# A change to a kernel

A Trainium2 kernel in raw Bass. Each change is traced through the code before it is run; then its result is given, and at the end why.

## The inputs

From the reference program:

~~~python
D_MODEL = 1024
BATCH = 1
SEQ = 256
DEPTH = 1
FOURIER_GROUPS = 4
FOURIER_GROUP_DIM = 128
D_FOURIER = FOURIER_GROUPS * FOURIER_GROUP_DIM
D_CONV = D_MODEL
CONV_WIDTH = 3
N_BRANCHES = 2
D_IN_PROJ = D_FOURIER + 3 * D_CONV + N_BRANCHES * D_MODEL
N_EXPERTS = 16
EC_CAPACITY = 2
D_EXPERT = 2048
N_MOD = 6
RMS_EPS = 1e-6
PLE_DIM = 256
EPS = 1e-6
LRU_WIDTH = 1024
LRU_BLOCKS = 8
LRU_BLOCK = LRU_WIDTH // LRU_BLOCKS
LRU_CONV = 4
LRU_C = 8.0
N_HEADS = 8
HEAD_DIM = 128
N_KV_HEADS = 2
GROUP = N_HEADS // N_KV_HEADS
ATTN_WIDTH = N_HEADS * HEAD_DIM
KV_WIDTH = N_KV_HEADS * HEAD_DIM
IDX_HEADS = 8
IDX_DIM = 64
TOPK_MAX = 256
Q_BLOCK = 128
N_BUCKETS = 32
MAX_DISTANCE = 128
D_FF = 3072
FFN_CONV = 3
IN_SPLITS = (LRU_WIDTH, LRU_WIDTH, ATTN_WIDTH, KV_WIDTH, KV_WIDTH,
             IDX_HEADS * IDX_DIM, IDX_DIM, IDX_HEADS, D_MODEL, D_MODEL)
IN_WIDTH = sum(IN_SPLITS)
DEPTH_3 = 2
N_MIXERS = 3
HEAD_DIM_3 = 64
N_HEADS_3 = D_MODEL // HEAD_DIM_3
D_FF_3 = 2816
def setup_inputs(seed=0):
    out = dict(first_inputs(seed))
    for name, value in second_inputs(seed + 1).items():
        if name != "x":
            out[name + "_2"] = value
    for name, value in third_inputs(seed + 2).items():
        if name != "x":
            out[name + "_3"] = value
    return out
def setup_inputs(seed=0):
    import zlib
    import numpy as np
    out = dict(_drawn_inputs(seed))
    spreads = {}
    factors = {'g_norm_mix': 3.415,
     'b_gate': 7.129,
     'g_norm_moe': 4.852,
     'b_router': 8.0,
     'lru_conv_b_2': 3.728,
     'lru_ba_2': 8.0,
     'lru_bx_2': 8.0,
     'q_norm_2': 7.429,
     'k_norm_2': 7.9,
     'ffn_conv_b_2': 8.0,
     'ple_norm_2': 6.779,
     'ffn1_norm_3': 8.0,
     'mix_norm_3': 8.0,
     'ffn2_norm_3': 8.0,
     'nsa_ck_pe_3': 8.0,
     'swa_sinks_3': 166.33,
     'final_norm_3': 186.408,
     'nsa_cv_pe_3': 8.0}
    for name, (base, spread) in spreads.items():
        noise = np.random.default_rng([zlib.crc32(name.encode()), seed]).standard_normal(out[name].shape)
        drawn = base * np.exp(spread * noise) if base else spread * noise
        out[name] = jnp.asarray(drawn.astype(out[name].dtype))
    for name, factor in factors.items():
        out[name] = (out[name] * factor).astype(out[name].dtype)
    return out
~~~

## The kernel

This version passes the check below. Parts that the changes do not touch are left out, as marked.

~~~python
from contextlib import ExitStack
import numpy as np
import concourse.bass as bass
from concourse import mybir
T, D = 256, 1024
P = 128
TT, DC = T // P, D // P
EPS = 1e-6
NEG = -1e30
NE, CAP, DE = 16, 32, 2048
F2, F3 = 3072, 2816
NSLOT, SLAB = 3, 4096
# ... lines 13 to 53 left out
    at, where, cols = 0, {}, []
# ... lines 55 to 76 left out
def row_inputs(v):
# ... lines 78 to 80 left out
    at, where, rows = 0, {}, []
# ... lines 82 to 95 left out
    def add(self, name, kinds, frees=(), times=1, split=0):
        self.split0[name], self.split_body[name] = self.splits, split
        self.splits += split * times
        for k in range(times):
            self.split_end += [self.batches + k * len(kinds) + f + 1 for f in frees[:split]]
        self.batch0[name], self.work0[name], self.slab0[name] = self.batches, self.works, self.slabs
        self.kinds[name], self.times[name] = kinds, times
        self.slab0_body[name] = len(frees)
        for k in range(times):
            self.slab_end += [self.batches + k * len(kinds) + f + 1 for f in frees]
        self.batches += times * len(kinds)
        self.works += times * kinds.count("W")
        self.slabs += times * len(frees)
# ... lines 109 to 112 left out
def nsa_at(m, part, i=0):
# ... lines 114 to 119 left out
def pv2_at(m, part, d=0):
# ... lines 121 to 123 left out
def swa_at(m, part, i=0):
    if part == "scores":
        return swa_at(m - 2, "first")
    if part == "out":
        return swa_at(m + 1, "first") + (0 if m == 7 else 3 if m < 5 else 2)
    if part == "turned":
# ... lines 130 to 136 left out
MOD_COLS = (range(16), range(8, 16), range(8))
MOD_AFTER = {1: 1, 6: 2}
def make_plan():
    p = Plan()
# ... lines 141 to 150 stand in the diff
    p.add("conv_out", "WWWW", [1, 3], split=2)
    p.add("w_o0", "A", [0], split=1)
    p.add("w_o1", "A", [5], split=1)
    p.add("norm1a", "WW")
# ... lines 155 to 157 left out
    p.add("norm1b", "WW")
    p.add("router", "WW")
# ... lines 160 to 163 left out
    p.add("gather0", "WW")
    cells = "A" * 3 + "W"
    one = cells + cells + "W" + "WW" + "WW" + cells + "A"
# ... lines 167 to 222 left out
def network(nc, dram, out, const_at, col_at, row_at):
# ... lines 224 to 229 left out
    def sb(name, shape):
        return ctx.enter_context(nc.sbuf_tensor(name, shape, fp32))
    twins = {}
    def twinned(name, shape):
        with nc.sbuf_tensor(name, shape, fp32) as plain:
            pass
        twins[name] = ctx.enter_context(nc.sbuf_tensor(f"{name}_r", shape, fp32r))
        return plain
    def sem(name):
        return ctx.enter_context(nc.semaphore(name))
# ... lines 240 to 242 left out
    ring = [twinned(f"ring{i}", [P, SLAB]) for i in range(NSLOT)]
    consts = sb("consts", [P, n_const])
    cols = sb("cols", [P, n_col])
    rows = sb("rows", [P, n_row])
    x = sb("x", [P, TT, D])
    XA, A56 = twinned("XA", [P, 4096]), twinned("A56", [P, 4096])
    xn = XA[:, 0:2048].rearrange("p (t d) -> p t d", t=TT)
# ... lines 250 to 252 left out
    HT = twinned("HT", [P, 4096])
    hT = HT[:, 2048:4096].rearrange("p (c t) -> p c t", t=T)
    AB, AC = twinned("AB", [P, 4096]), twinned("AC", [P, 4096])
    A3, A4 = (twinned(f"A{i}", [P, 2048]) for i in (3, 4))
    XB = twinned("XB", [P, 4096])
    A0, mod_acc = XB[:, 0:2048], XB[:, 2048:4096]
    twins["A0"] = twins["XB"][:, 0:2048]
    A = [A0, AC[:, 0:2048], AC[:, 2048:4096], A3, A4, A56[:, 0:2048], A56[:, 2048:4096], HT[:, 0:2048],
# ... lines 261 to 264 left out
    g_w_high = twins["AC"][:, 3584:3968].rearrange("p (k n) -> p k n", n=48)
    g_w_low = twins["w_nsa_gate"]
# ... lines 267 to 270 left out
    ones = sb("ones", [P, P])
    ones_mean = sb("ones_mean", [P, P])
    diag = sb("diag", [P, TT, P])
# ... lines 274 to 280 left out
    def const(name, shape=None, **k):
        at, n = const_at[name]
        v = consts[:, at:at + n]
        return v.rearrange(shape, **k) if shape else v
# ... lines 285 to 287 left out
        at, n = row_at[name]
# ... lines 289 to 294 left out
    ident = const("ident")
# ... lines 296 to 298 left out
    ss, ms, rstd = narrow(2), narrow(2), narrow(2)
    ss4, rstd_half = narrow(4), narrow(2)
    sg4, ms4, rstd4 = narrow(4), narrow(4), narrow(4)
    c_act = narrow(8)
# ... lines 303 to 305 left out
    uf = A[0][:, 0:1024].rearrange("p (t n) -> p t n", t=TT)
    dft_v = A[1][:, :].rearrange("p (g n) -> p g n", g=4)
# ... lines 308 to 354 left out
    h_high, h_low = h_both[:, 0, :, :], h_both[:, 1, :, :]
    u_high, u_low = fm(twins["AB"][:, 0:2048]), fm(twins["AC"][:, 0:2048])
    h2_high, h2_low = fm(twins["AB"][:, 0:2048]), fm(twins["AB"][:, 2048:4096])
    hid_high = twins["A8"][:, 0:1536].rearrange("p (f t) -> p f t", t=T)
    hid_low = twins["A0"][:, 0:1536].rearrange("p (f t) -> p f t", t=T)
    y_high, y_low = (twins["A0"][:, at:at + 1024].rearrange("p (g t) -> p g t", g=4) for at in (0, 1024))
# ... lines 361 to 363 left out
    def halves(name, s):
        pieces = split_areas(name, s)
        if len(pieces) == 1:
            at, area = pieces[0]
            n = area.shape[1] // 2
            pieces = [(at, area[:, 0:n]), (at + n, area[:, n:2 * n])]
        return pieces
# ... lines 371 to 455 left out
    bank_pair = [ctx.enter_context(nc.psum_tensor(f"bank_pair{i}", [P, 1024], fp32)) for i in range(2)]
    bank = [pair[:, at:at + 512] for pair in bank_pair for at in (0, 512)]
    bank += [ctx.enter_context(nc.psum_tensor(f"bank{i}", [P, 512], fp32)) for i in range(4, 8)]
    acc = [[bank[0], bank[1]], [bank[2], bank[3]]]
    products_done = sem("products_done")
    bank_copied = [sem(f"bank_copied{i}") for i in range(4)]
    slab_loaded = [sem(f"slab_loaded{i}") for i in range(NSLOT)]
# ... lines 463 to 468 stand in the diff
    ident_loaded = sem("ident_loaded")
    tables_loaded = sem("tables_loaded")
    fills_done = sem("fills_done")
    own = {"dve": sem("dve_own")}
    def filled(eng, name, i, it=0):
        eng.wait_ge(products_done, plan.done(name, i) + it * len(plan.kinds[name]))
# ... lines 475 to 481 stand in the diff
    def mod_chunk(eng, n):
        eng.wait_ge(mod_loaded[MOD_CELLS[n]], 16 * MOD_CELLS[:n + 1].count(MOD_CELLS[n]))
        return A[MOD_CELLS[n]]
    def work_bank(name, i):
        return bank[4 + plan.work(name, i) % 4]
    def copied(eng, name, i, it=0):
        w = plan.work(name, i)
        eng.wait_ge(bank_copied[w % 4], w // 4 + 1 + it * (plan.kinds[name].count("W") // 4))
    def frees(ins, name, i):
        return ins.then_inc(bank_copied[plan.work(name, i) % 4], 1)
    class Chain:
        def __init__(self, eng, which):
            self.eng, self.sem, self.n, self.off = eng, own[which], 0, 0
        def __call__(self, ins):
            ins.then_inc(self.sem, 1)
            self.n += 1
            self.eng.wait_ge(self.sem, self.n + self.off)
    def wide(a, dim, n):
        shape = list(a.shape)
        assert shape[dim] == 1
        shape[dim] = n
        return a.broadcast_to(shape)
    names = ("c_act_ready", "mod_added", "mod_ready", "x_new", "squares_done", "mean_ready", "rstd_ready",
             "xn_ready", "conv_ready", "z_ready", "logit_ready", "exp_ready", "prob_ready", "mask_ready",
             "zeroed", "sel_ready", "sel_prob_ready", "xe_ready", "w_scaled", "slots_ready", "e_y_ready", "rows_out", "bias_in",
             "lam_exp_in", "lam_exp_out", "sp_ready", "gate_rows", "ua_ready", "tanh_done", "decay_done", "mult_in",
             "mult_out", "scan_done", "lru_ready", "qk_ready", "relu_used", "att_in", "att_exp",
# ... lines 509 to 515 stand in the diff
    N_INPUTS, N_FILLS = 16 * 9, 4
    R_NORMS = [2, 4, 6, 7, 8, 9, 10, 11]
    def x_parts(k, n):
        return 4 * (k - 1) + n if k <= 2 else 8 + 4 * (k - 4) + n
    def squares_upto(k):
        return (2, 6, 14)[k] if k <= 2 else 14 + 4 * (k - 3)
    def norm_no(k):
        return k + 1 if k <= 2 else k
# ... lines 524 to 531 left out
    def cell_ready(eng, i, pair, m=0):
        if m == 1 or m == 2:
            eng.wait_ge(early_loaded[m - 1], 16)
        if m == 1:
            return XB
        eng.wait_ge(cell_loaded[i % NCELL], 48 * pair + 16 * (i // NCELL + 1))
        return cell[i % NCELL]
    dft_seq = const("dft_seq", "p (t n) -> p t n", t=TT)
    block = ctx.enter_context(nc.Block())
    @block.sync
    def _(sp):
        def k_rows(w, c0, n):
            return w[:, c0:c0 + n].rearrange("(k p) n -> p k n", p=P)
        def two_halves(slot, src, n):
            dst = ring[slot][:, 0:8 * n].rearrange("p (k n) -> p k n", k=8)
            return [(dst[:, 4 * a:4 * a + 4, :], src[:, 4 * a:4 * a + 4, :]) for a in range(2)]
        def row_block(slot, w, r0, n):
            dst = ring[slot][:, 0:n * D].rearrange("p (k n) -> p k n", k=n)
# ... lines 550 to 552 left out
        def row_block_at(slot, w, r0, n):
            dst = ring[slot][:, 0:n * D].rearrange("p (k n) -> p k n", k=n)
# ... lines 555 to 557 left out
        def gate_up(slot, w, f0, width):
            dst = ring[slot][:, :].rearrange("p (k n) -> p k n", k=8)
# ... lines 560 to 562 left out
        def load(name, s, halves, it=0, after=None):
# ... lines 564 to 567 left out
            if n >= NSLOT:
                sp.wait_ge(products_done, (plan.slab_end[n - NSLOT] if after is None else after))
            for dst, src in halves:
                sp.dma_start(dst, src).then_inc(slab_loaded[n % NSLOT], 16)
        def slot(name, s):
            return (plan.slab0[name] + s) % NSLOT
        def dense(name, w, n_slabs, c0=0):
            for s in range(n_slabs):
                load(name, s, two_halves(slot(name, s), k_rows(w, c0 + 512 * s, 512), 512))
        def loop(name, slab):
# ... lines 578 to 580 left out
            with sp.Fori(1, plan.times[name]) as it:
                for s in range(body):
                    n = plan.slab0[name] + body + s
                    load(name, s, slab(s, it), after=plan.slab_end[n - NSLOT] + (it - 1) * len(plan.kinds[name]))
        def modulation(*chunks):
            for n in chunks:
                before = [i for i in range(n) if MOD_CELLS[i] == MOD_CELLS[n]]
                if before:
                    sp.wait_ge(S["mod_added"], before[-1] + 1)
                if n == MOD_CELLS.index(1, DC):
                    sp.wait_ge(products_done, plan.done("dft_b", 1))
                g, k = n // DC, n % DC
                sp.dma_start(A[MOD_CELLS[n]][:, :], dram("w_ada")[k * P:(k + 1) * P, 2048 * g:2048 * g + 2048])\
# ... lines 594 to 600 stand in the diff
            modulation(*chunks_after.get(s, ()))
        load("fourier_out", 0, row_block(slot("fourier_out", 0), dram("w_fourier"), 0, 4))
        load("conv_out", 0, two_halves(slot("conv_out", 0), k_rows(dram("w_conv_out"), 0, 512), 512))
        w_gate_e, w_up_e, w_down_e = dram("w_gate_e"), dram("w_up_e"), dram("w_down_e")
        def expert_cell(i, pair, half=False):
            j, e = i % 12, 2 * pair + i // 12
            if j < 8:
                w = w_gate_e if j < 4 else w_up_e
                src = w[bass.ds(e * D + (j % 4) * 256, 256), :]
# ... lines 610 to 613 left out
            sp.dma_start(cell[i % NCELL][:, at:4096], src[:, at:4096]).then_inc(cell_loaded[i % NCELL], 16)
        def early_cells():
            src = w_down_e[NE * DE - DE:NE * DE - DE + 1024, :].rearrange("(c p k) n -> p c (k n)", c=2, p=P)
            sp.wait_ge(products_done, plan.done("maskT", 0))
            sp.dma_start(XB[:, :], src[:, 0, :]).then_inc(early_loaded[0], 16)
            sp.wait_ge(S["gate_rows"], 2)
            sp.dma_start(late_down, src[:, 1, 0:2048]).then_inc(early_loaded[1], 16)
# ... lines 621 to 627 left out
        for i in range(NCELL):
            if i == 0:
                sp.wait_ge(products_done, plan.done("conv_out", 3))
            if i == 1:
                sp.wait_ge(S["z_ready"], 4)
            if i in (3, 5):
                sp.wait_ge(products_done, plan.done("w_o0" if i == 3 else "w_o1b", 0))
            if i == 7:
                sp.wait_ge(products_done, plan.done("router", 1))
            expert_cell(i, 0)
        early_cells()
        for i in range(NCELL, 24):
            sp.wait_ge(products_done, cell_used(i, 0))
            expert_cell(i, 0)
        with sp.Fori(1, NE // 2 - 1) as pair:
            for i in range(24):
                sp.wait_ge(products_done, cell_used(i, pair))
                expert_cell(i, pair)
        last0 = plan.batch0["experts_last"]
        for i in range(24):
            if i == EARLY:
                continue
            sp.wait_ge(products_done, cell_used(i, NE // 2 - 1) if i < NCELL
# ... lines 651 to 715 left out
    def _(pe):
        mm = nc.tensor.matmul
        def open_bank(name, i, it=0):
            w = plan.work(name, i)
            if w >= 4:
                pe.wait_ge(bank_copied[w % 4], w // 4 + it * (plan.kinds[name].count("W") // 4))
            return bank[4 + w % 4]
        def slab(name, s, it=0):
            return loaded(pe, name, s, it)
        def split_slab(name, s, it=0):
# ... lines 726 to 729 left out
            def at(c, n):
                if c >= second and not whole:
                    whole.append(pe.wait_ge(S["low_ready"], 2 * number))
                start, area = [a for a in areas if a[0] <= c][-1]
                return area[:, c - start:c - start + n], low[:, c:c + n]
            return at
        def mm3(out_, lhs, rhs, start, stop):
            mm(out_, lhs[0], rhs[0], start=start, stop=False, skip_group_check=True)
            mm(out_, lhs[0], rhs[1], start=False, stop=False, skip_group_check=True)
            return mm(out_, lhs[1], rhs[0], start=False, stop=stop, skip_group_check=True)
        def h_parts(k, at=0, n=T):
            return h_high[:, k, at:at + n], h_low[:, k, at:at + n]
        def batch(ins):
            ins.then_inc(products_done, 1)
        def all_copied(name, idx):
            for i in idx:
                copied(pe, name, i)
# ... lines 747 to 770 left out
        def fresh(k):
            def parts(c, at=0, n=T):
                if c % 2:
                    copied(pe, NORMS[k], c // 2)
                else:
                    pe.wait_ge(S["low_norm"], 4 * split_norm(k) + c // 2 + 1)
                return h_parts(c, at, n)
            return parts
        def rstd_row(k):
            pe.wait_ge(S["r_diag"], R_NORMS.index(k) + 1)
            mm(bank[0][:, 0:T], ones[:, :], diag[:, :, :].rearrange("p t j -> p (t j)"), start=True, stop=True)\
                .then_inc(S["r_summed"], 1)
        def feature_major(name, b0, s, src, n_k, n_f=4, stride=512, c0=0, ready=None, behind=None,
                          batches=None):
# ... lines 785 to 820 left out
        def to_acc3(name, s, high, low, h=None, ts=range(TT), ready=None):
            w = split_slab(name, s)
            for t in ts:
                tile = slice(t * P, (t + 1) * P)
                for k in range(DC):
                    if ready and t == ts[0]:
                        ready(k)
                    last = mm3(acc[t][s if h is None else h][:, :], (high[:, k, tile], low[:, k, tile]), w(512 * k, 512),
# ... lines 829 to 831 left out
        def modulation_sum(g):
            pe.wait_ge(S["mod_added"], DC * (g + 1))
            b = open_bank(f"mod{g}", 0)
            for j in MOD_COLS[g]:
                chunk = paired_chunk(mod_acc, j) if g else mod_acc[:, j * P:(j + 1) * P]
                last = mm(b[:, j:j + 1], chunk, ones[:, 0:1], start=True, stop=True)
            batch(last)
# ... lines 839 to 871 stand in the diff
        feature_major3("fourier_out", 0, 0, lambda k: (y_high[:, k, :], y_low[:, k, :]), 4, n_f=8, stride=D)
        pe.wait_ge(S["conv_ready"], 1)
        for s in range(2):
# ... lines 875 to 884 left out
        for k in range(DC):
            last = mm(b[:, 0:NE], ones[:, :], w_shifted[:, k, :], start=(k == 0), stop=(k == DC - 1))
# ... lines 887 to 908 left out
        pe.wait_ge(S["xT_first"], 2)
# ... lines 910 to 915 left out
        pe.wait_ge(S["squares_done"], squares_upto(1))
# ... lines 917 to 1015 left out
        def h2_parts(k, at=0, n=T):
# ... lines 1017 to 1128 left out
        def gate_up_tile(name, i, w, j, it=0, parts=h_parts):
# ... lines 1130 to 1136 left out
        def gate_up_wide(name, i, w, j, it=0, parts=None):
# ... lines 1138 to 1414 left out
    def _(act):
        run = nc.scalar.activation
        def copy_out(name, i, dst, n=512, scale=1.0, rows_=P, it=0):
            filled(act, name, i, it)
            frees(run(dst, work_bank(name, i)[0:rows_, 0:n], ACT.Copy, scale=scale), name, i)
        def squares(k):
            for t in range(TT):
                run(junk[:, t, :], x[:, t, :], ACT.Square, accum_out=ss[:, t:t + 1]).then_inc(S["squares_done"], 1)
        def part_squares(k, h):
            for t in range(TT):
                p = TT * h + t
                act.wait_ge(S["x_new"], x_parts(k, p + 1))
                run(acc[t][h][:, :], x[:, t, 512 * h:512 * h + 512], ACT.Square, scale=D ** -0.5,
                    accum_out=ss4[:, p:p + 1]).then_inc(S["squares_done"], 1)
        def raw_norm(k, name, gain):
            part_squares(k, 0)
            for g in range(4):
                filled(act, name, g)
                for c in range(2):
                    i = 2 * g + c
                    ins = run(h_high[:, i, :], work_bank(name, g)[:, c * T:(c + 1) * T], ACT.Identity,
                              scale=gain[:, i:i + 1])
                ins.then_inc(S["high_norm"], 1)
            part_squares(k, 1)
        def copy_rstd_row(k):
            n = R_NORMS.index(k)
            act.wait_ge(S["r_summed"], n + 1)
            run(r_row[:, :], bank[0][:, 0:T], ACT.Copy).then_inc(S["r_row_ready"], 1)
        def high(name, s, it=0):
            j = split_number(name, s) - 1
            if plan.times[name] == 1 and j >= 2 and not name.startswith("ffn") \
                    and name not in ("attn_out", "w_out2", "nsa_kv0"):
                act.wait_ge(products_done, plan.split_end[j - 2])
            w = loaded(act, name, s, it)
            for at, area in halves(name, s):
                run(area[:, :], w[:, at:at + area.shape[1]], ACT.Copy).then_inc(S["high_ready"], 1)
        def two(name, i, fn):
# ... lines 1452 to 1455 left out
        def rotate(i, bank_, scale=1.0):
            if i > 1:
                act.wait_ge(S["rope_ready"], i - 1)
            for q in range(4):
                to, at = 32 * q, 32 * (q ^ 1)
                ins = run(tmp[i % 2][to:to + 32, :], bank_[at:at + 32, :], ACT.Copy, scale=scale)
            ins.then_inc(S["rope_moved"], 1)
        act.wait_ge(cols_loaded, 16)
        act.wait_ge(fills_done, N_FILLS)
# ... lines 1465 to 1489 stand in the diff
            else:
                high("fourier_out", 0)
            if s == 2:
                act.wait_ge(S["masks16_ready"], 2)
            if s in (0, 6, 8):
                act.wait_ge(S["mod_added"], {0: 9, 6: 23, 8: 24}[s])
            for half in range(2):
                if s < 4:
                    at = 4 * (s % 2) + 2 * half
                    dst = (f_v, f_b)[s // 2][:, at:at + 2, :]
                    copy_out(f"in{s}", half, dst.rearrange("p g t -> p (g t)"))
                if s >= 6:
                    i = 2 * (s - 6) + half
# ... lines 1503 to 1508 stand in the diff
        high("w_o1", 0)
        part_squares(1, 0)
        for g in range(2):
            copy_out("norm1a", g, xT[:, 2 * g:2 * g + 2, :].rearrange("p c t -> p (c t)"))
        for t in range(TT):
            act.wait_ge(S["x_new"], x_parts(1, 3 + t))
            run(acc[t][1][:, :], x[:, t, 512:D], ACT.Square, scale=D ** -0.5,
                accum_out=ss4[:, 2 + t:3 + t]).then_inc(S["squares_done"], 1)
            if t == 0:
                filled(act, "norm1b0", 0)
                for g in range(2):
                    run(xT[:, 4 + 2 * g:6 + 2 * g, 0:P],
                        work_bank("norm1b", g)[:, :].rearrange("p (c t) -> p c t", c=2)[:, :, 0:P], ACT.Copy)\
                        .then_inc(S["xT_first"], 1)
# ... lines 1523 to 1539 left out
        for h in range(2):
            for t in range(TT):
                p = TT * h + t
                act.wait_ge(S["x_new"], x_parts(2, p + 1))
                part = slice(512 * h, 512 * h + 512)
                for dst, src, total in ((acc[t][h][:, :], acc[t][h][:, :], ss4),
                                        (junk[:, t, part], x[:, t, part], sg4)):
                    run(dst, src, ACT.Square, scale=D ** -0.5,
                        accum_out=total[:, p:p + 1]).then_inc(S["squares_done"], 1)
        copy_rstd_row(2)
        for i in range(4):
            two_ = slice(2 * i, 2 * i + 2)
            act.wait_ge(S["h_scaled"], i + 1)
            run(h2_high[:, two_, :], hT[:, two_, :], ACT.Copy).then_inc(S["h2_high"], 1)
# ... lines 1554 to 1579 left out
        def ri(i):
            dst, bias = ((l_a, "lru_ba_2"), (l_i, "lru_bx_2"))[i // 4]
# ... lines 1582 to 1696 left out
        def ffn3(n, k, before=None, i=0):
# ... lines 1698 to 1719 left out
        for b in range(2):
# ... lines 1721 to 1726 left out
            for t in range(TT):
                ins = run(v3[:, b, t, :], work_bank("nsa_kv12", 2 * b + 1)[:, t * T:(t + 1) * T], ACT.Identity,
                          scale=rstd[:, t:t + 1])
# ... lines 1730 to 1765 left out
        for m in range(8):
# ... lines 1767 to 1778 left out
            run(o_high[:, m, :], work_bank("nsa_heads", nsa_at(m, "out"))[:, 0:T], ACT.Copy).then_inc(S["o_high"], 1)
# ... lines 1780 to 1788 left out
        act.wait_ge(S["rstd_ready"], norm_no(10))
        for t in range(TT):
            ins = run(v4[:, t, :], work_bank("swa_kv", 0)[:, T + t * P:T + (t + 1) * P], ACT.Identity,
                      scale=rstd[:, t:t + 1])
# ... lines 1793 to 1799 left out
        def swa_high(m):
            filled(act, "swa_heads", swa_at(m, "out"))
            run(o_high[:, m, :], work_bank("swa_heads", swa_at(m, "out"))[:, 0:T], ACT.Copy).then_inc(S["o_high"], 1)
        for i in range(4):
# ... lines 1804 to 1806 left out
            copy_out("swa_q", Q_AT["swa_q"][i], q3[:, 2 * i:2 * i + 2, :].rearrange("p g t -> p (g t)"),
                     scale=64 ** -0.5)
# ... lines 1809 to 1823 left out
    def _(pool):
        pool.dma_start(cols[:, :], dram("cols")).then_inc(cols_loaded, 16)
        fills = [(ones[:, :], 1.0), (ones_mean[:, :], 1.0 / P),
                 (neg_half[:, :], -0.5), (eps_col[:, :], EPS)]
        assert len(fills) == N_FILLS
        for dst, v in fills:
            nc.gpsimd.memset(dst, v).then_inc(fills_done, 1)
        mod_chunk(pool, 1)
        pool.dma_start(x[:, :, :], dram("x").rearrange("(t p) d -> p t d", p=P)).then_inc(x_loaded, 16)
        pool.dma_start(consts[:, 0:P], dram("consts")[:, 0:P]).then_inc(ident_loaded, 16)
        pool.wait_ge(fills_done, N_FILLS)
        def rsqrt(k):
            pool.wait_ge(S["mean_ready"], norm_no(k))
            dst, src = (rstd4, ms4) if k == 2 else (rstd, ms)
# ... lines 1838 to 1844 stand in the diff
                 (w_router[:, :, :].rearrange("p (c q) n -> p c q n", q=2), dram("w_router").rearrange("(c p q) n -> p c q n", p=P, q=2)),
                 (w_kiwi[:, :, :], dram("w_in_2")[:, 4096:4168].rearrange("(k p) n -> p k n", p=P)),
                 (w_nsa_gate[:, :, :], dram("nsa_w_in_3")[:, 2560:2608].rearrange("(k p) n -> p k n", p=P)),
                 (ck_w2[:, :], dram("nsa_ck_w2_3")), (cv_w2[:, :], dram("nsa_cv_w2_3")),
# ... lines 1849 to 1851 left out
        for dst, src in loads:
            pool.dma_start(dst, src).then_inc(inputs_loaded, 16)
# ... lines 1854 to 1863 left out
        src = bass.AP(tensor=skew.tensor, offset=T - 1 - P, ap=[[8 * 512 - 1, P], [512, 8], [1, T]])
# ... lines 1865 to 1870 left out
        pool.dma_start(row("gate_m"), wide(dram("final_norm"), 0, P)).then_inc(S["final_row_in"], 16)
        for k in range(4, len(NORMS)):
            rsqrt(k)
    @block.vector
    def _(dve):
        v = nc.vector
# ... lines 1877 to 1893 stand in the diff
                at, area = halves(name, s)[half]
                dve.wait_ge(S["high_ready"], 2 * split_number(name, s, it) - 1 + half)
                part = slice(at, at + area.shape[1])
                v.tensor_tensor(twins[f"ring{slot}"][:, part], ring[slot][:, part], area[:, :].bitcast(fp32),
                                      ALU.subtract).then_inc(S["low_ready"], 1)
        def low_norm(k, name, gain):
            for i in range(DC):
                if i % 2 == 0:
                    dve.wait_ge(S["high_norm"], 4 * split_norm(k) + i // 2 + 1)
                ins = v.scalar_tensor_tensor(h_low[:, i, :], work_bank(name, i // 2)[:, (i % 2) * T:(i % 2 + 1) * T],
                                             gain[:, i:i + 1], h_high[:, i, :].bitcast(fp32),
                                             ALU.mult, ALU.subtract)
                if i % 2:
                    frees(ins, name, i // 2)
                else:
                    ins.then_inc(S["low_norm"], 1)
        def rstd_diag(k):
# ... lines 1911 to 1914 left out
            ins.then_inc(S["r_diag"], 1)
        def rstd_row_in(k):
            dve.wait_ge(S["r_row_ready"], R_NORMS.index(k) + 1)
# ... lines 1918 to 1934 left out
        def mod_add(*chunks):
            for n in chunks:
                w, c_k = mod_chunk(dve, n), c_act[:, n % DC:n % DC + 1]
                if n % DC:
                    dve.wait_ge(S["mod_added"], n)
                    ins = v.scalar_tensor_tensor(mod_acc[:, :], w[:, :], c_k, mod_acc[:, :], ALU.mult, ALU.add)
                else:
                    if n:
                        filled(dve, f"mod{n // DC - 1}", 2 if n > DC else 0)
# ... lines 1944 to 1952 stand in the diff
            frees(v.tensor_tensor(modc[:, 16 * g + j:16 * g + j + n], work_bank(name, 0)[:, j:j + n],
                                  col("b_ada", 16 * g + j, n), ALU.add), name, 0)
            for h in range(2 if g else 0):
                filled(dve, name, 1 + h)
                dst = row("gate_m" if g == 1 else "gate_f")[:, 512 * h:512 * h + 512]
                frees(v.tensor_tensor(dst, work_bank(name, 1 + h)[:, :], dst, ALU.add), name, 1 + h)
        def modulated_gain(dst, groups, scale_at, g):
            for m in groups:
                copied(dve, f"mod{m}", 0)
            v.scalar_tensor_tensor(dst, modc[:, scale_at:scale_at + 8], 1.0, col(g, 0, 8), ALU.add, ALU.mult)\
# ... lines 1963 to 1989 stand in the diff
                    v.tensor_copy(dst, src).then_inc(S["masks16_ready"], 1)
            if s == 2:
                modulation(1)
            mod_add(*{0: (12, 13, 14), 1: (15,)}.get(s, (12 + 2 * s, 13 + 2 * s) if s < 6 else ()))
# ... lines 1994 to 2031 left out
        for i in range(4):
            filled(dve, "fourier_out", i)
            two = slice(2 * i, 2 * i + 2)
# ... lines 2035 to 2038 left out
        for i in range(4):
# ... lines 2040 to 2042 left out
            two = slice(2 * i, 2 * i + 2)
# ... lines 2044 to 2059 left out
        for dst, by in ((w_scaled, g_moe), (w_shifted, modc[:, 24:32])):
            v.tensor_tensor(dst, w_router[:, :, :], wide(by.rearrange("p (k a) -> p k a", a=1), 2, NE), ALU.mult)\
                .then_inc(S["w_scaled"], 1)
        def add_gated(t, h, gate):
            part = slice(512 * h, 512 * h + 512)
# ... lines 2065 to 2097 left out
        for half in range(2):
            part = slice(64 * half, 64 * half + 64)
# ... lines 2100 to 2104 left out
        src = probT
# ... lines 2106 to 2212 left out
        for i in range(4):
            two = slice(2 * i, 2 * i + 2)
            v.tensor_tensor(hT[:, two, :], h_raw[:, two, :], r_two, ALU.mult).then_inc(S["h_scaled"], 1)
        for i in range(4):
            two = slice(2 * i, 2 * i + 2)
# ... lines 2218 to 2222 left out
            v.tensor_scalar(x[:, t, :], x[:, t, :], rstd4[:, t:t + 1], None, ALU.mult).then_inc(S["x_scaled"], 1)
# ... lines 2224 to 2322 left out
        def gated_lru(i):
            copied(dve, "gate_a", i)
            filled(dve, "lru_out", i)
            two = slice(2 * i, 2 * i + 2)
# ... lines 2327 to 2340 left out
        for m in range(4):
            i, two = pv2_at(m, "out"), slice(2 * m, 2 * m + 2)
# ... lines 2343 to 2348 left out
        for i in range(4):
            copied(dve, "gate_b", GATE_B_AT[i])
            filled(dve, "attn_out", i)
            two = slice(2 * i, 2 * i + 2)
# ... lines 2353 to 2523 left out
        for half in range(2):
            part = slice(64 * half, 64 * half + 64)
# ... lines 2526 to 2532 left out
        for i, (src, pe_) in enumerate(((kp, "nsa_ck_pe_3"), (vp, "nsa_cv_pe_3"))):
# ... lines 2534 to 2621 left out
        for half in range(2):
# ... lines 2623 to 2629 left out
        def swa_max(m):
            nm, two = nm3[:, 0, m % 2, :, :], slice(2 * m, 2 * m + 2)
# ... lines 2632 to 2692 left out
~~~

## The check

Each version is built for the chip and then run in the instruction-level simulator with its race detector on. The run must end, and the outputs must be finite and agree with the reference within bounds. A version can fail by a data race, a semaphore race, a deadlock, NaN or inf, wrong values, a read of memory that it has not written, or a refusal by the build. The simulator fills memory that was never written with NaN and refuses most reads of bytes that still belong to an earlier tile.

## Change 1, to the kernel above

~~~diff
--- before.py
+++ after.py
@@ -141,10 +141,10 @@
     p.add("norm0", "AAAA")
     p.add("mod0", "W")
     p.add("uf", "WW", [1], split=1)
-    p.add("dft_a", "WWWW")
-    p.add("dft_b", "WW")
     for s in range(10):
         p.add(f"in{s}", "WW", [1], split=1)
+        if s < 2:
+            p.add(*(("dft_a", "WWWW"), ("dft_b", "WW"))[s])
         if s in MOD_AFTER:
             p.add(f"mod{MOD_AFTER[s]}", "WWW")
     p.add("fourier_out", "WWWW", [3], split=1)
@@ -463,6 +463,7 @@
     cell_loaded = [sem(f"cell_loaded{i}") for i in range(NCELL)]
     early_loaded = [sem(f"early_loaded{i}") for i in range(2)]
     mod_loaded = {i: sem(f"mod_loaded{i}") for i in sorted(set(MOD_CELLS))}
+    first_half = [sem(f"first_half{i}") for i in range(2)]
     inputs_loaded = sem("inputs_loaded")
     cols_loaded = sem("cols_loaded")
     x_loaded = sem("x_loaded")
@@ -475,7 +476,7 @@
     def loaded(eng, name, s, it=0):
         n = plan.slab0[name] + s
         per_pass = plan.slab0_body[name] // NSLOT * 32 if plan.times[name] > 1 else 0
-        eng.wait_ge(slab_loaded[n % NSLOT], 32 * (n // NSLOT + 1) + it * per_pass)
+        eng.wait_ge(slab_loaded[n % NSLOT], 32 * (n // NSLOT + (n % NSLOT > 0)) + it * per_pass)
         return ring[n % NSLOT]
     def split_number(name, s, it=0):
         return plan.split0[name] + s + 1 + it * plan.split_body[name]
@@ -509,7 +510,7 @@
              "att_ready", "merged_ready", "merged_whole", "lru_whole", "o2_high", "conv_in", "gelu_done", "rope_ready", "rope_moved", "final_row_in", "high_ready",
              "low_ready", "high_norm", "h0_split", "y_high", "o_high", "hid_whole", "hid_split", "cmp_x_ready", "cmp_in",
              "cmp_exp", "cmp_ready", "max3_ready", "exp3_done", "masks16_ready", "p3_ready", "out_ready",
-             "out_stored", "low_norm", "x_scaled", "h_even", "relu_done", "h0_copied", "h_scaled", "h2_high", "h2_split", "xT_first", "r_diag", "r_summed", "r_row_ready", "rope_table", "ple_gated", "g_w_high", "g_w_low")
+             "out_stored", "low_norm", "x_scaled", "h_even", "relu_done", "h0_copied", "h_scaled", "h2_high", "h2_split", "xT_first", "r_diag", "r_summed", "r_row_ready", "rope_table", "ple_gated", "g_w_high", "g_w_low", "h0_whole", "h0_first", "mod_front", "uf_front")
     S = {n: sem(n) for n in names}
     NORMS = ["norm0", "norm1", "g_final", "norm2", "norm3", "norm4", "ffnorm0", "nsa_norm", "ffnorm1",
              "ffnorm2", "swa_norm", "ffnorm3", "final"]
@@ -594,7 +595,8 @@
                     .then_inc(mod_loaded[MOD_CELLS[n]], 16)
         modulation(*range(8))
         w_in = dram("w_in")
-        dense("uf", w_in, 1)
+        for half, (dst, src) in enumerate(two_halves(slot("uf", 0), k_rows(w_in, 0, 512), 512)):
+            sp.dma_start(dst, src).then_inc(first_half[half], 16)
         chunks_after = {1: range(8, 12), 2: range(12, 16), 3: (16, 17), 4: (18, 19), 5: (20, 21), 6: (22, 23)}
         for s in range(10):
             dense(f"in{s}", w_in, 1, 512 + 512 * s)
@@ -839,33 +841,61 @@
             for h in range(2 if g else 0):
                 b, at = open_bank(f"mod{g}", 1 + h), 1024 * (g - 1) + 512 * h
                 batch(mm(b[:, :], ones[:, :], mod_acc[:, at:at + 512], start=True, stop=True))
+        def warm(n):
+            for _ in range(n):
+                mm(bank[7][:, :], ones[:, :], wide(ones[:, 0:1], 1, 512), start=True, stop=True)
+        def first_modulation_sum():
+            b = open_bank("mod0", 0)
+            for j in MOD_COLS[0]:
+                if j == 0:
+                    pe.wait_ge(S["mod_front"], 1)
+                if j == 8:
+                    pe.wait_ge(S["mod_added"], DC)
+                last = mm(b[:, j:j + 1], mod_acc[:, j * P:(j + 1) * P], ones[:, 0:1], start=True, stop=True)
+            batch(last)
+        pe.wait_ge(S["mod_added"], 5)
+        warm(8)
         first_normT()
-        modulation_sum(0)
+        first_modulation_sum()
+        b = open_bank("uf", 0)
+        for k in range(DC):
+            if k % 2 == 0:
+                pe.wait_ge(S["h0_whole"], k // 2 + 1)
+            if k % 4 == 0:
+                pe.wait_ge(first_half[k // 4], 16)
+            last = mm(b[:, :], hT[:, k, 0:P], ring[0][:, 512 * k:512 * k + 512], start=(k == 0), stop=(k == DC - 1))
+            if k == 3:
+                last.then_inc(S["uf_front"], 1)
+        batch(last)
         w = split_slab("uf", 0)
-        for t in range(TT):
-            b = open_bank("uf", t)
-            for k in range(DC):
-                if t == 0 and k % 2 == 0:
-                    pe.wait_ge(S["h0_split"], k // 2 + 1)
-                last = mm3(b[:, :], h_parts(k, t * P, P), w(512 * k, 512), k == 0, k == DC - 1)
-            batch(last)
-        all_copied("uf", range(2))
-        pe.wait_ge(tables_loaded, 16)
-        for g in range(4):
-            b = open_bank("dft_a", g)
-            for t in range(TT):
-                last = mm(b[:, :], uf[:, t, g * P:(g + 1) * P], dft_seq[:, t, :], start=(t == 0), stop=(t == 1))
-            batch(last)
-        all_copied("dft_a", range(4))
-        for i in range(2):
-            b = open_bank("dft_b", i)
-            for j in range(2):
-                mm(b[:, j * T:(j + 1) * T], const("dft_cos"), dft_v[:, 2 * i + j, 0:T], start=True, stop=False)
-                last = mm(b[:, j * T:(j + 1) * T], const("dft_sin"), dft_v[:, 2 * i + j, T:2 * T],
-                          start=False, stop=True)
-            batch(last)
+        b = open_bank("uf", 1)
+        for k in range(DC):
+            if k % 2 == 0:
+                pe.wait_ge(S["h0_split"], k // 2 + 1)
+            last = mm3(b[:, :], h_parts(k, P, P), w(512 * k, 512), k == 0, k == DC - 1)
+        batch(last)
+        pe.wait_ge(S["h0_first"], 1)
+        def transform_a():
+            all_copied("uf", range(2))
+            pe.wait_ge(tables_loaded, 16)
+            for g in range(4):
+                b = open_bank("dft_a", g)
+                for t in range(TT):
+                    last = mm(b[:, :], uf[:, t, g * P:(g + 1) * P], dft_seq[:, t, :], start=(t == 0), stop=(t == 1))
+                batch(last)
+        def transform_b():
+            all_copied("dft_a", range(4))
+            for i in range(2):
+                b = open_bank("dft_b", i)
+                for j in range(2):
+                    mm(b[:, j * T:(j + 1) * T], const("dft_cos"), dft_v[:, 2 * i + j, 0:T], start=True, stop=False)
+                    last = mm(b[:, j * T:(j + 1) * T], const("dft_sin"), dft_v[:, 2 * i + j, T:2 * T],
+                              start=False, stop=True)
+                batch(last)
         for s in range(10):
             feature_major3(f"in{s}", 0, 0, h_parts)
+            if s < 2:
+                (transform_a, transform_b)[s]()
             if s in MOD_AFTER:
                 modulation_sum(MOD_AFTER[s])
         all_copied("dft_b", range(2))
@@ -1465,25 +1495,34 @@
         run(c_act, col("c", 0, 8), ACT.Silu).then_inc(S["c_act_ready"], 1)
         act.wait_ge(x_loaded, 16)
         squares(0)
-        high("uf", 0)
+        act.wait_ge(ident_loaded, 16)
+        act.wait_ge(S["rstd_ready"], norm_no(0))
+        for t in range(TT):
+            run(diag[:, t, :], ident, ACT.Copy, scale=rstd[:, t:t + 1]).then_inc(S["xn_ready"], 1)
+        for half, (at, area) in enumerate(halves("uf", 0)):
+            act.wait_ge(first_half[half], 16)
+            run(area[:, :], ring[0][:, at:at + area.shape[1]], ACT.Copy).then_inc(S["high_ready"], 1)
         act.wait_ge(S["mod_ready"], 1)
-        for g in range(4):
-            filled(act, "norm0", g)
-            for c in range(2):
-                k = 2 * g + c
-                for dst in (hT[:, k, :], h_high[:, k, :]):
-                    ins = run(dst, bank[g][:, c * T:(c + 1) * T], ACT.Identity,
+        for dst, made in ((hT, "h0_whole"), (h_high, "h0_copied")):
+            for g in range(4):
+                filled(act, "norm0", g)
+                for c in range(2):
+                    k = 2 * g + c
+                    ins = run(dst[:, k, :], bank[g][:, c * T:(c + 1) * T], ACT.Identity,
                               scale=g_mix[:, k:k + 1], bias=modc[:, k:k + 1])
-            ins.then_inc(S["h0_copied"], 1)
+                ins.then_inc(S[made], 1)
         high("in0", 0)
         for t in range(TT):
             copy_out("uf", t, uf[:, t, :])
-        for g in range(4):
-            copy_out("dft_a", g, dft_v[:, g, :])
-        for i in range(2):
-            filled(act, "dft_b", i)
-            run(y_high[:, 2 * i:2 * i + 2, :].rearrange("p g t -> p (g t)"), work_bank("dft_b", i)[:, :],
-                ACT.Copy).then_inc(S["y_high"], 1)
+        def transform_copies(s):
+            if s == 0:
+                for g in range(4):
+                    copy_out("dft_a", g, dft_v[:, g, :])
+            if s == 1:
+                for i in range(2):
+                    filled(act, "dft_b", i)
+                    run(y_high[:, 2 * i:2 * i + 2, :].rearrange("p g t -> p (g t)"), work_bank("dft_b", i)[:, :],
+                        ACT.Copy).then_inc(S["y_high"], 1)
         for s in range(10):
             if s < 9:
                 high(f"in{s + 1}", 0)
@@ -1503,6 +1542,7 @@
                     dst = (f_ga, f_gb)[i // 4]
                     two(f"in{s}", half, lambda f, b: run(dst[:, 2 * (i % 4) + f, :], b, ACT.Sigmoid,
                                                          bias=col("b_gate", 2 * i + f)))
+            transform_copies(s)
         high("conv_out", 0)
         high("conv_out", 1)
         high("w_o0", 0)
@@ -1838,7 +1878,8 @@
             nc.gpsimd.tensor_tensor(out=dst, in0=src, in1=neg_half[:, 0:src.shape[1]], op=ALU.pow)\
                 .then_inc(S["rstd_ready"], 1)
         rsqrt(0)
-        loaded(pool, "uf", 0)
+        for half in range(2):
+            pool.wait_ge(first_half[half], 16)
         pool.dma_start(consts[:, P:n_const], dram("consts")[:, P:n_const]).then_inc(tables_loaded, 16)
         pool.wait_ge(S["mod_added"], 3)
         loads = [(rows[:, :], wide(dram("rows"), 0, P)), (masks_in, dram("masks")),
@@ -1877,17 +1918,9 @@
         link = Chain(dve, "dve")
         def mean(k):
             dve.wait_ge(S["squares_done"], squares_upto(k))
-            if k == 0:
-                v.tensor_scalar(ms, ss, 1.0 / D, EPS, ALU.mult, ALU.add).then_inc(S["mean_ready"], 1)
-            else:
-                v.scalar_tensor_tensor(ms, ss4[:, 0:2], EPS, ss4[:, 2:4], ALU.add, ALU.add)\
-                    .then_inc(S["mean_ready"], 1)
+            v.scalar_tensor_tensor(ms, ss4[:, 0:2], EPS, ss4[:, 2:4], ALU.add, ALU.add)\
+                .then_inc(S["mean_ready"], 1)
             dve.wait_ge(S["rstd_ready"], norm_no(k))
-        def normalise(k, rows=False):
-            mean(k)
-            for t in range(TT):
-                dst, src = (xn, x[:, t, :]) if rows else (diag, ident)
-                v.tensor_scalar(dst[:, t, :], src, rstd[:, t:t + 1], None, ALU.mult).then_inc(S["xn_ready"], 1)
         def low(name, s, it=0, which=(0, 1)):
             slot = (plan.slab0[name] + s) % NSLOT
             for half in which:
@@ -1944,9 +1977,15 @@
                     ins = v.tensor_scalar(mod_acc[:, :], w[:, :], c_k, None, ALU.mult)
                 ins.then_inc(S["mod_added"], 1)
         mod_add(*range(6))
-        dve.wait_ge(ident_loaded, 16)
-        normalise(0)
-        mod_add(6, 7)
+        dve.wait_ge(S["squares_done"], squares_upto(0))
+        v.tensor_scalar(ms, ss, 1.0 / D, EPS, ALU.mult, ALU.add).then_inc(S["mean_ready"], 1)
+        mod_add(6)
+        w7 = mod_chunk(dve, DC - 1)
+        dve.wait_ge(S["mod_added"], DC - 1)
+        for half, made in enumerate(("mod_front", "mod_added")):
+            part = slice(1024 * half, 1024 * half + 1024)
+            v.scalar_tensor_tensor(mod_acc[:, part], w7[:, part], c_act[:, DC - 1:DC], mod_acc[:, part],
+                                   ALU.mult, ALU.add).then_inc(S[made], 1)
         def modulation(g):
             name, j, n = f"mod{g}", MOD_COLS[g][0], len(MOD_COLS[g])
             filled(dve, name, 0)
@@ -1963,27 +2002,32 @@
                 .then_inc(S["mod_ready"], 1)
         modulation(0)
         modulated_gain(g_mix, (0,), 8, "g_norm_mix")
+        dve.wait_ge(S["uf_front"], 1)
         low("uf", 0, which=(0,))
         for g in range(4):
-            if g == 1:
-                low("uf", 0, which=(1,))
             dve.wait_ge(S["h0_copied"], g + 1)
             two = slice(2 * g, 2 * g + 2)
-            v.tensor_tensor(h_low[:, two, :], hT[:, two, :], h_high[:, two, :].bitcast(fp32), ALU.subtract)\
+            v.tensor_tensor(h_low[:, two, P:T], hT[:, two, P:T], h_high[:, two, P:T].bitcast(fp32), ALU.subtract)\
                 .then_inc(S["h0_split"], 1)
+        filled(dve, "uf", 0)
+        low("uf", 0, which=(1,))
+        v.tensor_tensor(h_low[:, :, 0:P], hT[:, :, 0:P], h_high[:, :, 0:P].bitcast(fp32), ALU.subtract)\
+            .then_inc(S["h0_first"], 1)
         low("in0", 0)
         mod_add(*range(8, 12))
-        for i in range(2):
-            dve.wait_ge(S["y_high"], i + 1)
-            two = slice(2 * i, 2 * i + 2)
-            frees(v.tensor_tensor(y_low[:, two, :].rearrange("p g t -> p (g t)"), work_bank("dft_b", i)[:, :],
-                                  y_high[:, two, :].rearrange("p g t -> p (g t)").bitcast(fp32), ALU.subtract),
-                  "dft_b", i)
+        def transform_low():
+            for i in range(2):
+                dve.wait_ge(S["y_high"], i + 1)
+                two = slice(2 * i, 2 * i + 2)
+                frees(v.tensor_tensor(y_low[:, two, :].rearrange("p g t -> p (g t)"), work_bank("dft_b", i)[:, :],
+                                      y_high[:, two, :].rearrange("p g t -> p (g t)").bitcast(fp32), ALU.subtract),
+                      "dft_b", i)
         for s in range(8):
             if s == 7:
                 modulation(2)
             low(f"in{s + 1}", 0)
             if s == 1:
+                transform_low()
                 dve.wait_ge(tables_loaded, 16)
                 dve.wait_ge(inputs_loaded, N_INPUTS)
                 for dst, src in ((ident16[:, :], ident), (masks16[:, :, :].rearrange("p a s -> p (a s)"), masks_in)):
~~~

### Trace

1. Hunks in order.
 - Plan: `dft_a` moves after `in0`, `dft_b` after `in1`; work numbers change.
 - Semaphores: `first_half[0..1]` added, plus `h0_whole`, `h0_first`, `mod_front`, `uf_front`.
 - `loaded`: the target for slot 0 falls by 32.
 - SP: slab 0 (`ring[0]`) is signalled on `first_half`.
 - PE: `warm(8)` into `bank[7]`; a split mod0 sum; `uf` tile 0 as plain fp32 from `hT` and `ring[0]`; tile 1 by `mm3`; transforms placed in the loop.
 - ACT: writes `diag`, takes two slab halves, writes `hT` then `h_high`, makes later transform copies.
 - Pool: waits on both `first_half`.
 - DVE: `normalise` removed, mean 0 inlined, chunk 7 split in two, `h_low` split by token half, `y_low` moved to s=1.

2. Slab counts. The expression is `32 * (n // NSLOT + (n % NSLOT > 0))`. n=0 gives 0, n=1 and n=2 give 32, n=3 gives 32, n=4 gives 64, n=6 gives 64. Slot 0 receives its first 32 from n=3, so n=3→32 and n=6→64 are exact, and loop passes add the same `per_pass`. The n=0 wait is empty. Who then guards `ring[0]`? PE waits `first_half[k // 4]` at k=0 and 4, ACT waits each half before copying it, and Pool waits both. DVE `low` follows `high_ready`. All readers are covered. Each `first_half` gets one DMA of 16, and the full 16 is awaited, which is what the Trainium skill's DMA page asks for.

3. Work numbers. mod0=w0, uf=w1,w2, in0=w3,w4, dft_a=w5..w8, in1=w9,w10, dft_b=w11,w12, mod1=w13..w15, in2=w16,w17. PE issues in that order: `feature_major3("in0")`, `transform_a`, in1, `transform_b`, `modulation_sum(1)`. w4 waits for mod0's copy, w9 and w10 for dft_a 0 and 1, w11 and w12 for dft_a 2 and 3, w15 for dft_b 0, w16 for dft_b 1. Batch order agrees with `p.add`, so `plan.done` stays right.

4. Warm matmuls. `bank[7]` is first used by w3, later on the same PE queue with its own start, and nothing reads the warm result. `ones` comes from Pool memsets. ACT waits `fills_done` before `c_act_ready`, and five `mod_added` products use `c_act`, so the wait for 5 follows the fills. The moving operand is 512 columns with step 0, and the output is one 2 KiB bank. Legal.

5. Chunk 7. `mod_add(6)` leaves `mod_added` at 7, and DVE waits for 7. Half 0 writes `mod_acc[:, 0:1024]` and raises `mod_front`; half 1 writes 1024:2048 and raises `mod_added` to 8. PE reads j=0..7 (columns 0..1023) after `mod_front`, and j=8..15 after 8. SP may reload chunk 7's cell on count 8; could half 0 still be reading it? DVE is strict FIFO and half 1 follows half 0, so count 8 stands after both. `mod_add(8)` first waits `filled(dve, "mod0", 0)`, so PE is done with `mod_acc`.

6. Norm. DVE reads `ss` after `squares_done` 2 and writes `ms`; Pool raises `rstd_ready` to 1. ACT waits `ident_loaded` and `rstd_ready`, then writes `diag[:, t, :]` with two `xn_ready` increments, as many as the deleted DVE loop made. The operands are SBUF, and a [P,1] scale pointer is something an ACTIVATE takes. DVE lost its own waits on `ident_loaded` and `rstd_ready`. Its next use of `ident` comes after `h0_copied`, raised by ACT after those waits; the next `ms` write is later still. Ordered. Whether an omitted line still calls `normalise` cannot be seen.

7. uf tile 0. ACT writes `hT` for g=0..3 with `h0_whole` 1..4; PE at k=0,2,4,6 waits 1..4. At k=3 the matmul raises `uf_front`; DVE waits it before `low("uf", 0, which=(0,))` overwrites the first piece. With pieces of 2048 columns, k=0..3 used exactly 0:2048. The second piece is overwritten only after `filled(dve, "uf", 0)`, i.e. after k=7. `split_areas` is omitted, but its one-piece case gives 2048. `hT` and `ring[0]` are the plain fp32 names, so this product needs no split.

8. uf tile 1 and later. DVE waits `h0_copied` g+1, by which time ACT has also finished `hT`. It writes `h_low[:, two, P:T]` and raises `h0_split` 1..4; PE reads only tokens P:T. Then DVE waits tile 0 done, makes the second low piece, writes tokens 0:P and raises `h0_first`. PE tile 1 needs `low_ready` 2, which DVE makes without needing tile 1. PE waits `h0_first` before in0 reads all of T. No cycle; every `h_low` byte has a writer before its read.

9. The loop, s=0. ACT: `high("in1")` waits for uf's end, then `mod_added` 9, then copies in0 and dft_a. DVE: low in0, chunks 8..11, low in1, chunks 12..14. The in1 slab (n=2) is issued before chunks 8..11, so it does not wait on them. s=1: ACT makes high in2, copies in1, writes `y_high`. DVE: low in2, `transform_low`, chunk 15. PE: in1, dft_b, mod1 (needs `mod_added` 16 and w11 freed). `transform_low` precedes chunk 15 and frees w11. This closes without a cycle, except for the next point.

10. SP holds a guard: `if n == MOD_CELLS.index(1, DC)` it waits for dft_b batch 1. dft_b now follows in1, which needs `low("in1")`, and DVE reaches that only after `mod_add(*range(8, 12))`. Is the first cell-1 chunk among 8..11? If so, SP waits dft_b, DVE waits the chunk, and PE waits DVE: a cycle. If it is 12 or later, in2 is already loaded and `low("in1")` precedes chunk 12, so dft_b can complete. `MOD_CELLS` is left out, so the cycle is not shown.

11. Lifetimes. `uf` (A0, 0:1024) and `dft_v` (A1) now live across the in0 and in1 copies into `f_v`. The place of `f_v` is omitted; ACT's wait for 9 shows only that chunk 8 may touch it. `y_high` overlaps `uf`, but dft_b follows dft_a, which alone reads `uf`. `dft_v` is read only by dft_b. `y_low` lies in A0 columns 1024:2048, off both.

12. Later rounds. s=2: ACT needs `masks16_ready` 2, raised by DVE at s=1 after `transform_low`; DVE `modulation(1)` follows w13..w15. `high("in3")` waits for in1's end, already issued. `all_copied("dft_b")` after the loop meets counts made at s=1. Nothing stalls.

13. Weighing. No printed line yields a fault. The riskiest new access is DVE's overwrite of `ring[0]` while PE reads it raw, closed by `dve.wait_ge(S["uf_front"], 1)` and `filled(dve, "uf", 0)`. The remaining risk is the omitted cell table: first a deadlock through chunk 8..11, then an `f_v` overlap with `dft_v`. The forecast is a pass.

Verdict before the run: it passes the check (chance of passing: 72 in 100).

### Result

The version passed the check. It also gave the right result on a Trainium2 chip.

## Why change 1 passed

A near version failed with a data race:

~~~text
RaceCondition: Single-core race (core 0)
READ(ring0) without proper synchronization with prior op WRITE(ring0_r) which is DVE instruction #13, but this READ is only synchronized with DVE instructions through #12.
Prior Instruction I-12328 : DVE TensorTensor wait:S[high_ready]>=1 out=[dt.float32r@ring0_r_set:[[4096, 128], [1, 2048]]] in=[dt.float32@ring0_set:[[4096, 128], [1, 2048]], dt.float32@AB_r_set:[[4096, 128], [1, 2048]]] op=AluOpType.subtract  update:S[low_ready]++1
[cut]
~~~

From that version to this one:

~~~diff
--- before.py
+++ after.py
@@ -511,5 +511,5 @@
              "low_ready", "high_norm", "h0_split", "y_high", "o_high", "hid_whole", "hid_split", "cmp_x_ready", "cmp_in",
              "cmp_exp", "cmp_ready", "max3_ready", "exp3_done", "masks16_ready", "p3_ready", "out_ready",
-             "out_stored", "low_norm", "x_scaled", "h_even", "relu_done", "h0_copied", "h_scaled", "h2_high", "h2_split", "xT_first", "r_diag", "r_summed", "r_row_ready", "rope_table", "ple_gated", "g_w_high", "g_w_low", "h0_whole", "h0_first", "mod_front")
+             "out_stored", "low_norm", "x_scaled", "h_even", "relu_done", "h0_copied", "h_scaled", "h2_high", "h2_split", "xT_first", "r_diag", "r_summed", "r_row_ready", "rope_table", "ple_gated", "g_w_high", "g_w_low", "h0_whole", "h0_first", "mod_front", "uf_front")
     S = {n: sem(n) for n in names}
     NORMS = ["norm0", "norm1", "g_final", "norm2", "norm3", "norm4", "ffnorm0", "nsa_norm", "ffnorm1",
@@ -865,4 +865,6 @@
                 pe.wait_ge(first_half[k // 4], 16)
             last = mm(b[:, :], hT[:, k, 0:P], ring[0][:, 512 * k:512 * k + 512], start=(k == 0), stop=(k == DC - 1))
+            if k == 3:
+                last.then_inc(S["uf_front"], 1)
         batch(last)
         w = split_slab("uf", 0)
@@ -2001,5 +2003,6 @@
         modulation(0)
         modulated_gain(g_mix, (0,), 8, "g_norm_mix")
-        low("uf", 0)
+        dve.wait_ge(S["uf_front"], 1)
+        low("uf", 0, which=(0,))
         for g in range(4):
             dve.wait_ge(S["h0_copied"], g + 1)
@@ -2008,4 +2011,5 @@
                 .then_inc(S["h0_split"], 1)
         filled(dve, "uf", 0)
+        low("uf", 0, which=(1,))
         v.tensor_tensor(h_low[:, :, 0:P], hT[:, :, 0:P], h_high[:, :, 0:P].bitcast(fp32), ALU.subtract)\
             .then_inc(S["h0_first"], 1)
~~~

The easiest place to break is `ring[0]`. PE now reads it unsplit as the moving operand of `uf` tile 0, in `mm(b[:, :], hT[:, k, 0:P], ring[0][:, 512 * k:512 * k + 512], ...)`, while DVE's `low` overwrites the same bytes through `ring0_r`. `low` waits only on ACT's `high_ready`, which says nothing about PE.

Columns 0:2048 serve k=0..3. The k=3 matmul carries `last.then_inc(S["uf_front"], 1)`, and DVE waits `uf_front` before `low("uf", 0, which=(0,))`. Columns 2048:4096 serve k=4..7; `filled(dve, "uf", 0)` now stands before `low("uf", 0, which=(1,))`.

The near version ran `low("uf", 0)` right after `modulated_gain`, with neither wait. Its message names I-12328, a DVE subtract writing columns 0:2048 of `ring0_r` after `high_ready` 1, and a READ of `ring0` not ordered with it. The reader is cut off; it is likely the PE matmul for k=0..3, since ACT's copy of that half precedes `high_ready` 1. The deciding rule comes from the message and code: a plain read and a write under the twin name touch the same bytes and need a semaphore between them. The near version left the second piece unguarded too, but the message shown reports only the first.

Before the change PE read this slab only through `split_slab`, whose high and low pieces were meant to follow the split, so it had no raw read to protect.

The trace in hindsight. Steps 7 and 8 decided it: `uf_front` guards columns 0:2048, `filled(dve, "uf", 0)` guards the rest, and tile 1 needs `low_ready` 2 without a cycle. The near version's message confirms that the first guard is needed. The work numbers w0 to w17, the slab targets and the split index for `in3` recount as written. Step 10 rested on the omitted `MOD_CELLS`; the pass rules out the deadlock it described, so the first cell-1 chunk from 8 on is not among 8 to 11. Step 11 rested on the omitted place of `f_v`; the pass shows no overlap that fails. Step 7's 2048-column pieces came partly from an omitted function, and the message shows that width.

To carry over. When a matmul starts reading a buffer raw that another engine later overwrites in place through a twin name, check that each overwritten piece waits for the last matmul reading that piece, not merely for the copy made from it.
